# A change to a kernel

A Trainium2 kernel in raw Bass. Each change is traced through the code before it is run; then its result is given, and at the end why.

## The inputs

From the reference program:

~~~python
D_MODEL = 1024
BATCH = 1
SEQ = 128
DEPTH = 2
DEC_BATCH = 1
DEC_SEQ = 256
PAST_LEN = 128
GRID_W = 64
N_RG = (DEPTH + 1) // 2
N_GLA = DEPTH // 2
N_ADA = 6
EPS = 1e-6
D_RNN = D_MODEL
CONV_W = 4
CONV_LEFT = 2
RG_BLOCKS = 16
RG_BW = D_RNN // RG_BLOCKS
RG_C = 8.0
GLA_HEADS = 4
GLA_DK = D_MODEL // 2 // GLA_HEADS
GLA_DV = D_MODEL // GLA_HEADS
GLA_QK = GLA_HEADS * GLA_DK
GLA_V = GLA_HEADS * GLA_DV
GLA_RANK = 16
GLA_TAU = 16.0
GLA_CHUNK = 64
GLA_IN = 2 * GLA_QK + 2 * GLA_V + 2 * GLA_RANK
PEER_HEADS = 8
PEER_NKEYS = 128
PEER_N = PEER_NKEYS * PEER_NKEYS
PEER_DKEY = 256
PEER_HALF = PEER_DKEY // 2
PEER_TOPK = 16
PEER_BLOCK = 128
kernel_name = 'hybrid_rglru_gla_peer_diffusion_step'
~~~

The reference program's inputs, by name, type and shape:

~~~text
x_prompt: float32 [1, 128, 1024]
x_sample: float32 [1, 256, 1024]
state_rglru: float32 [1, 1, 2, 1024]
state_gla: float32 [1, 1, 2, 4, 128, 256]
c: float32 [1, 1024]
c_ctx: float32 [1024]
norm1_g: float32 [2, 1024]
norm2_g: float32 [2, 1024]
ada_w: float32 [2, 1024, 6144]
ada_b: float32 [2, 6144]
peer_wq: float32 [2, 1024, 2048]
peer_k1: float32 [2, 8, 128, 128]
peer_k2: float32 [2, 8, 128, 128]
peer_u: float32 [2, 16384, 1024]
peer_v: float32 [2, 16384, 1024]
rg_w_in: float32 [1, 1024, 2048]
rg_conv_w: float32 [1, 4, 1024]
rg_conv_b: float32 [1, 1024]
rg_wa: float32 [1, 2, 16, 64, 64]
rg_ba: float32 [1, 2, 1024]
rg_wi: float32 [1, 2, 16, 64, 64]
rg_bi: float32 [1, 2, 1024]
rg_lambda: float32 [1, 2, 1024]
rg_w_out: float32 [1, 1024, 1024]
gla_w_in: float32 [1, 1024, 3104]
gla_w_alpha: float32 [1, 2, 16, 512]
gla_b_alpha: float32 [1, 2, 512]
gla_norm_g: float32 [1, 1024]
gla_w_out: float32 [1, 1024, 1024]
final_norm_g: float32 [1024]
~~~

## The kernel

This version passes the check below. Parts that the changes do not touch are left out, as marked.

~~~python
from contextlib import ExitStack
import concourse.bass as bass
from concourse import mybir
P = 128
D = 1024
C = D // P
TP, TS = 128, 256
T = TP + TS
NT = T // P
DEPTH = 2
NMOD = 6
GRID_W = 64
ROWS = TS // GRID_W
EPS_COL = 0
SLABS = 4
SW = 256
PAD_L, PAD_R = 2, 1
WX = T + PAD_L + PAD_R
# ... lines 19 to 21 left out
CH = 64
NCH = T // CH
RANK = 16
TAU = 16.0
PH, NK, TOPK = 8, 128, 16
NEXP = NK * NK
NB = NT * PH
# ... lines 29 to 34 stand in the diff
NEG = -3.0e38
F32 = mybir.dt.float32
U32 = mybir.dt.uint32
# ... lines 38 to 52 left out
PLACE = {item: k for k, item in enumerate(SEQ)}
_more = PLACE["rg_out", 0]
SLOT = [k % (SLABS + 2) if k < _more else (k - _more) % SLABS for k in range(len(SEQ))]
# ... lines 56 to 58 left out
GLA_PLAN = ["g0", "g1", "kt", "g2", "att", "g3", "g4", "u0", "g5", "u1", "g6", "o0", "g7", "n0",
# ... lines 60 to 78 stand in the diff
    with ctx:
        def sb(name, shape, dt=F32):
            return ctx.enter_context(nc.sbuf_tensor(name, shape, dt))
        sems = {}
        def sem(name):
            if name not in sems:
                sems[name] = ctx.enter_context(nc.semaphore(name))
            return sems[name]
        xT = sb("xT", [P, C, T])
        slab = [sb(f"slab{i}", [P, C, SW]) for i in range(SLABS)]
        arena = sb("arena", [P, 8 * AW])
        xtok = sb("xtok", [P, C * WX])
        area = sb("area", [P, 6656])
        keys = sb("keys", [P, 2 * PH * NK])
        vec = sb("vec", [P, V_END])
        ident = sb("ident", [P, P])
        ones = sb("ones", [P, P])
        zrow = sb("zrow", [1, P])
        iota16 = sb("iota16", [P, TOPK])
# ... lines 98 to 102 left out
        lamv = sb("lamv", [P, 5, 2 * C])
# ... lines 104 to 110 stand in the diff
        A = [arena[:, i * AW:(i + 1) * AW] for i in range(8)]
# ... lines 112 to 135 left out
        wal = xtok[0:2 * RANK, 2 * D:3 * D].rearrange("r (d k) -> r d k", d=2)
        zT = small[0:2 * RANK, 0:T]
        ada_rows = small[:, 0:512]
        gdec = small[:, 768:768 + 2 * HEADS * NCH]
        mask = keys[:, 0:8 * CH].bitcast(U32)
        attm = area[:, 2 * C * T:2 * C * T + 8 * CH]
        att2 = keys[:, 8 * CH:8 * CH + NT * HEADS * P].rearrange("p (t h i) -> p t h i", t=NT, h=HEADS)
# ... lines 143 to 153 stand in the diff
        i12 = sb("i12", [P, 2, TOPK])
        posu = sb("posu", [P, TOPK], U32)
        abu = sb("abu", [P, 2, TOPK], U32)
# ... lines 157 to 168 stand in the diff
        wts = [sb(f"wts{i}", [P, TOPK]) for i in range(NT)]
        psum = ctx.enter_context(nc.psum_tensor("psum", [P, 8 * 512], F32))
        bank = [psum[:, i * 512:(i + 1) * 512] for i in range(8)]
        acc = [psum[:, t * D:(t + 1) * D] for t in range(NT)]
        slab_in = [sem(f"slab_in{i}") for i in range(SLABS + 2)]
        u_in = [sem(f"u_in{i}") for i in range(US)]
        v_in = [sem(f"v_in{i}") for i in range(VS)]
        u_free, v_free = sem("u_free"), sem("v_free")
        (vec_in, const_in, x_in, pos_in, bd_in, gla_small_in, mask_in, s0_in) = (
# ... lines 178 to 187 stand in the diff
            def wait_used(k):
                name, j = SEQ[k]
                if name == "ada":
                    sp.wait_ge(sem("ada_used"), j + 1)
                elif name != "gla_in":
                    sp.wait_ge(sem(name + "_mm"), 2 * j + 2)
                elif j < 4:
                    sp.wait_ge(sem("qk_mm"), 2 * j + 2)
                elif j < 8:
                    sp.wait_ge(sem("v_mm"), NT * (j - 3))
                else:
                    sp.wait_ge(sem("g_mm"), 2 * (j - 8) + 2)
            sources = {"rg_in": rg_w_in[0], "rg_out": rg_w_out[0], "gla_in": gla_w_in[0, :, 0:3 * D],
                       "gla_out": gla_w_out[0]}
            def stream(first, end):
                for k in range(first, end):
# ... lines 204 to 208 left out
                    sp.dma_start(slab[SLOT[k]][:, :, :],
                                 w.rearrange("(c p) n -> p c n", p=P)[:, :, n * SW:(n + 1) * SW]
                                 ).then_inc(slab_in[SLOT[k]], 16)
# ... lines 212 to 220 stand in the diff
            wait_used(LAST_IN[SLABS + 1])
            sp.wait_ge(sem("rg_gate_mm"), 32)
            stream_wq(0)
            sp.wait_ge(sem("rg_fin"), 1)
            sp.dma_start(st_rg, rgfin[:, :, :]).then_inc(sem("st_rg_out"), 16)
            stream(PLACE["gla_in", 0], len(SEQ))
            for h in range(HEADS):
                sp.wait_ge(sem("gla_state"), 10 * (h + 1))
                for d in range(2):
                    sp.dma_start(st_gla[d, h], state[h % 2][:, d, d, :]).then_inc(sem(f"st_gla_out{h % 2}"), 16)
            sp.wait_ge(sem("att_used"), 1)
            sp.dma_start(keys[:, :], keys_t[:, 1, :]).then_inc(keys_in, 16)
            for i in range(2):
                sp.wait_ge(sem(f"st_gla_out{i}"), 16 * HEADS)
            stream_wq(1)
            for i in range(4):
                sp.wait_ge(sem("y_ready"), 2 * (i + 1))
                sp.dma_start(y_t[:, 2 * i:2 * i + 2, :], hT[:, 2 * i:2 * i + 2, :]).then_inc(sem("y_out"), 16)
            sp.wait_ge(sem("y_out"), 64)
            sp.wait_ge(sem("st_rg_out"), 16)
        @block.gpsimd
        def _(pool):
            pool.memset(area[:, 0:4 * C * P], 0.0).then_inc(sem("bd_zero"), 1)
            pool.memset(ones[:, :], 1.0).then_inc(sem("ones_set"), 1)
            pool.memset(zrow[:, :], 0.0).then_inc(sem("ones_set"), 1)
            def gathers(layer):
# ... lines 247 to 275 stand in the diff
        def _(act):
# ... lines 277 to 281 left out
            act.activation(cond[:, :, :].rearrange("p c s -> p s c"),
                           vec[:, V_COND:V_COND + 16].rearrange("p (s c) -> p s c", s=2),
# ... lines 284 to 291 stand in the diff
                    for half in range(2):
                        act.dma_start(bd[64 * half:64 * half + 64, 2 * d + kind, :, 64 * half:64 * half + 64],
                                      w[0, d].rearrange("(c two) i j -> two i c j", two=2)[half]).then_inc(bd_in, 16)
            link(act.activation(lamv[:, 0, :], vec[:, V_LAM:V_LAM + 2 * C], ACT.Abs))
            act.activation(lamv[:, 1, :], lamv[:, 0, :], ACT.Exp, scale=-1.0).then_inc(sem("lam_exp"), 1)
            def rows(group):
# ... lines 298 to 300 left out
                act.activation(ada_rows, bank[5 + group % 3], ACT.Copy).then_inc(sem("ada_rows"), 1)
# ... lines 302 to 305 left out
            def deviation(n):
                act.wait_ge(sem("ss_ready"), n + 1)
                act.activation(sd[:, :], bank[4][:, 0:T], ACT.Sqrt, scale=1.0 / D,
                               bias=vec[:, V_EPS:V_EPS + 1]).then_inc(sem("sd_ready"), 1)
# ... lines 310 to 325 left out
            def modulate_for_peer(layer):
# ... lines 327 to 332 left out
                def query(half):
                    act.wait_ge(sem("first_q_mm"), 2 * layer + half + 1)
                    act.activation(qT[half][:, 0:P], bank[6 + half][:, 0:P], ACT.Copy).then_inc(sem("first_q_ev"), 1)
# ... lines 336 to 340 left out
                sample(range(0, 2))
# ... lines 342 to 391 stand in the diff
                    act.activation(xtok[:, g * 512:(g + 1) * 512], bank[4 + g % 2], ACT.Copy
# ... lines 393 to 403 stand in the diff
            rows(0)
            modulate(0)
            act.wait_ge(sem("xpad_zero"), 1)
            for n in range(C):
                act.wait_ge(sem("rg_in_mm"), n + 1)
                act.activation(xpad[:, n, PAD_L:PAD_L + TP], bank[n % 4][:, 0:TP], ACT.Copy)
# ... lines 410 to 412 left out
            for d in range(2):
                if d == 1:
                    rows(2)
                for kind, dst, col in ((0, g_a[d], V_BA), (1, g_i[d], V_BI)):
                    for c in range(C):
                        n = (2 * d + kind) * C + c
                        act.wait_ge(sem("rg_gate_mm"), n + 1)
                        act.activation(dst[:, c, :], bank[n % 4][:, 0:WX], ACT.Sigmoid,
                                       bias=vec[:, col + d * C + c:col + d * C + c + 1]
# ... lines 422 to 485 left out
                    act.wait_ge(sem("kst_used"), 1)
# ... lines 487 to 500 left out
                        act.wait_ge(sem("o_rstd"), h)
# ... lines 502 to 510 left out
        def _(pe):
# ... lines 512 to 563 left out
            def routing(layer):
                for g in range(6):
# ... lines 566 to 569 left out
                    for i in range(4):
                        mm = pe.transpose(bank[4 + g % 2][:, i * P:(i + 1) * P],
                                          hP[:, (g % 2) * 4 + i, (g // 2) * P:(g // 2 + 1) * P], ident[:, :])
                    mm.then_inc(sem("xt_mm"), 1)
            def peer(layer):
                def first_tile():
                    pe.wait_ge(wq_in, 16 * (PH * layer + 1))
                    for half in range(2):
                        for c in range(C):
                            pe.wait_ge(sem("h_ready"), 16 * (2 * layer + 1) + c + 1)
                            mm = pe.matmul(bank[6 + half][:, 0:P], wq_slab[:, c, half * P:(half + 1) * P],
                                           hP[:, c, 0:P], start=(c == 0), stop=(c == C - 1))
                        mm.then_inc(sem("first_q_mm"), 1)
                    for half in range(2):
                        pe.wait_ge(sem("first_q_ev"), 2 * layer + half + 1)
# ... lines 585 to 592 stand in the diff
                                           hP[:, c, t0 * P:T], start=(c == 0), stop=(c == C - 1))
# ... lines 594 to 619 stand in the diff
                pe.wait_ge(sem("h_ready"), 32 * (layer + 1))
                routing(layer)
                queries(0, 1)
                scores(0, 1)
                pe.wait_ge(sem("xt_ev"), 6 * (layer + 1))
                for t in range(NT):
# ... lines 626 to 634 stand in the diff
                        pe.wait_ge(sem("x_ev"), C * (2 * layer + 2) + c - 3)
                    for t in range(NT):
                        mm = pe.transpose(bank[c % 4][:, t * P:(t + 1) * P],
                                          xtok[:, t * D + c * P:t * D + (c + 1) * P], ident[:, :])
                    mm.then_inc(sem("peer_mm"), 1)
# ... lines 640 to 693 left out
                    square_sum(1, n - 5)
            for c in range(3, C):
                square_sum(1, c)
            peer(0)
            pe.wait_ge(gla_small_in, 16)
            for c in range(C):
                pe.wait_ge(sem("h_ready"), 32 + 2 * (c + 1))
                mm = pe.matmul(bank[0][0:2 * RANK, 0:T], wz[:, c, :], hT[:, c, :], start=(c == 0), stop=(c == C - 1))
            mm.then_inc(sem("z_mm"), 1)
            pe.wait_ge(sem("z_ev"), 1)
            pe.wait_ge(gla_small_in, 48)
            for i in range(8):
                if i >= 4:
                    pe.wait_ge(sem("la_ev"), i - 3)
                pe.matmul(bank[(2 + i) % 4][:, 0:T], wal[:, i // 4, (i % 4) * DK:(i % 4 + 1) * DK],
# ... lines 709 to 750 left out
                        pe.wait_ge(sem("att_ev"), t - 1)
# ... lines 752 to 769 left out
                            pe.wait_ge(sem("att_ev"), 3)
# ... lines 771 to 830 left out
        def _(dve):
# ... lines 832 to 852 left out
            def modulation(group):
# ... lines 854 to 863 left out
                ins.then_inc(sem("ada_mod"), 1)
                if group % 3 != 1:
                    part = group % 3 // 2
# ... lines 867 to 872 left out
            def norm(n):
# ... lines 874 to 878 left out
                for a, b, c, width in pieces:
                    if c == 0:
                        link(dve.reciprocal(rstd[:, a:b], sd[:, a:b]))
# ... lines 882 to 916 stand in the diff
                for c in range(C):
                    dve.wait_ge(sem("peer_mm"), C * layer + c + 1)
                    for sgm, (a, b) in enumerate(SEG):
                        ins = dve.scalar_tensor_tensor(xT[:, c, a:b], bank[c % 4][:, a:b],
                                                       mods_of[layer][:, 5 * C + c, sgm:sgm + 1], xT[:, c, a:b],
                                                       ALU.mult, ALU.add)
                    ins.then_inc(sem("x_ev"), 1)
# ... lines 924 to 972 stand in the diff
            dve.memset(A[2][:, 0:C * WPAD], 0.0).then_inc(sem("xpad_zero"), 1)
            for c in range(C):
                dve.wait_ge(sem("rg_in_ev"), c + 1)
                cw = [vec[:, V_CW + c * 4 + j:V_CW + c * 4 + j + 1] for j in range(4)]
                link(dve.tensor_scalar(xr[:, c, :], xpad[:, c, 0:WX], cw[0], vec[:, V_CB + c:V_CB + c + 1], ALU.mult,
                                       ALU.add))
                for j in range(1, 4):
                    ins = dve.scalar_tensor_tensor(xr[:, c, :], xpad[:, c, j:j + WX], cw[j], xr[:, c, :], ALU.mult,
# ... lines 981 to 983 left out
                ins.then_inc(sem("xr_ready"), 1)
            modulation(1)
            modulation(2)
            for d in range(2):
# ... lines 988 to 993 left out
                for c in range(C):
                    for s_, (a, b) in enumerate(((0, TP), (S0, WX))):
                        w_ = slice(a, b) if d == 0 else (slice(b - 1, a - 1, -1) if a else slice(b - 1, None, -1))
                        h0 = vec[:, V_H0 + d * C + c:V_H0 + d * C + c + 1] if s_ else 0.0
                        dve.tensor_tensor_scan(g_i[d][:, c, w_], g_a[d][:, c, w_], g_b[d][:, c, w_], h0, ALU.mult,
                                               ALU.add).then_inc(sem("rg_scan"), 1)
# ... lines 1000 to 1006 left out
            for c in range(0, C, 2):
                cc = slice(c, c + 2)
                link(dve.tensor_tensor(h_sum[:, cc, :], g_i[0][:, cc, :], g_i[1][:, cc, :], ALU.add))
                dve.tensor_tensor(gate_br[:, cc, 0:TP], gate_br[:, cc, 0:TP], h_sum[:, cc, 0:TP], ALU.mult
# ... lines 1011 to 1017 stand in the diff
                    modulation(5)
                dve.wait_ge(sem("rg_out_mm"), c + 1)
                for s_, (a, b) in enumerate(SEG):
                    ins = dve.scalar_tensor_tensor(xT[:, c, a:b], bank[c % 4][:, a:b], mods_of[0][:, 2 * C + c, s_:s_ + 1],
                                                   xT[:, c, a:b], ALU.mult, ALU.add)
                ins.then_inc(sem("x_ev"), 1)
# ... lines 1024 to 1027 left out
            dve.tensor_copy(zT, bank[0][0:2 * RANK, 0:T]).then_inc(sem("z_ev"), 1)
            keep = qin
            link(dve.memset(keep, 1.0))
            for d, col in ((0, 0), (1, CH - 1)):
                ins = dve.memset(keep[:, d * 1536:(d + 1) * 1536].rearrange("p (n i) -> p n i", i=CH)[:, :, col:col + 1],
# ... lines 1033 to 1061 left out
                dve.tensor_tensor(qin[:, halves[d]], la[:, halves[d]], qv, ALU.mult).then_inc(sem("qin_ready"), 1)
            dve.wait_ge(sem("gla_e"), 5)
# ... lines 1064 to 1070 stand in the diff
                dve.wait_ge(sem("att_mm"), t + 1)
                link(dve.memset(attm, 0.0))
                link(dve.copy_predicated(attm, mask, bank[4 + t % 2]))
                for r in (0, CH):
# ... lines 1075 to 1081 stand in the diff
                nonlocal n_u
                st = state[h % 2]
# ... lines 1084 to 1086 left out
                for d, chunks in ((0, (0, 1, 2, 3, 4)), (1, (1, 0, 5, 4, 3))):
                    for i, n in enumerate(chunks):
# ... lines 1089 to 1092 left out
                        if i == 0:
                            ins = dve.tensor_copy(st[:, d, nxt, :], u)
                        else:
                            g = gdec[:, d * 24 + h * NCH + n:d * 24 + h * NCH + n + 1]
                            ins = dve.scalar_tensor_tensor(st[:, d, nxt, :], prev, g, u, ALU.mult, ALU.add)
                        ins.then_inc(sem("gla_state"), 1)
# ... lines 1099 to 1101 left out
            for h in range(HEADS):
                if h + 1 < HEADS:
                    states(h + 1)
                dve.wait_ge(sem("o_ev"), 4 * (h + 1))
# ... lines 1106 to 1112 stand in the diff
                                                  rstd[:, :], ALU.mult, ALU.mult))
                    ins = dve.tensor_tensor(oT[:, c, :], oT[:, c, :], silu_g[:, c, :], ALU.mult)
# ... lines 1115 to 1121 stand in the diff
                                         xT[:, c, 0:TP], ALU.mult, ALU.add)
                xs = xT[:, c, TP:T].rearrange("p (r w) -> p r w", r=ROWS)
                dve.scalar_tensor_tensor(xs, bank[c % 4][:, TP:T].rearrange("p (w r) -> p r w", r=ROWS),
                                         mods_of[1][:, 2 * C + c, 1:2], xs, ALU.mult, ALU.add
# ... lines 1126 to 1168 left out
    keys = np.stack([a["peer_k1"], a["peer_k2"]], axis=2)
    keys = np.ascontiguousarray(keys.transpose(4, 0, 1, 2, 3).reshape(P, DEPTH, 2 * PH * NK))
# ... lines 1171 to 1182 left out
    ins = [nc.dram_tensor("in_" + k, v.shape, mb.dt.from_np(v.dtype), kind="ExternalInput").ap() for k, v in arrays.items()]
# ... lines 1184 to 1192 left out
~~~

## The check

Each version is built for the chip and then run in the instruction-level simulator with its race detector on. The run must end, and the outputs must be finite and agree with the reference within bounds. A version can fail by a data race, a semaphore race, a deadlock, NaN or inf, wrong values, a read of memory that it has not written, or a refusal by the build. The simulator fills memory that was never written with NaN and refuses most reads of bytes that still belong to an earlier tile.

## Change 1, to the kernel above

~~~diff
--- before.py
+++ after.py
@@ -29,6 +29,7 @@
 US, VS, DS = 8, 16, 8
 LAST_PARTS = (range(0, 8), range(8, 12), range(12, 16))
 NSTEP = NB - 1 + len(LAST_PARTS)
+AHEAD = 2
 RG_C = 8.0
 GELU_C = 0.7978845608028654
 AW = 3120
@@ -60,19 +61,15 @@
             "o1", "u2", "n1", "o2", "u3", "n2", "o3", "n3"]
 class Chain:
     def __init__(self, eng, sem):
-        self.eng, self.sem, self.base, self.n = eng, sem, 0, 0
-    def __call__(self, ins, apart=None):
+        self.eng, self.sem, self.n = eng, sem, 0
+    def mark(self, ins):
         self.n += 1
         ins.then_inc(self.sem, 1)
-        self.eng.wait_ge(self.sem, self.base + self.n)
-        if apart:
-            apart(self.eng)
-    def enter(self, rounds_before, per_round):
-        self.start, self.per, self.n = self.base + self.n, per_round, 0
-        self.base = self.start + rounds_before * per_round
-    def leave(self, rounds):
-        assert self.n == self.per, (self.n, self.per)
-        self.base, self.n = self.start + rounds * self.per, 0
+        return self.n
+    def need(self, n):
+        self.eng.wait_ge(self.sem, n)
+    def __call__(self, ins):
+        self.need(self.mark(ins))
 def build(nc, x_t, pos_t, vecs, ident_d, mask_d, iota_d, keys_t, ada_w, peer_wq, peer_u, peer_v, rg_w_in,
           rg_wa, rg_wi, rg_w_out, gla_w_in, w_alpha, state_gla, gla_w_out, y_t, st_rg, st_gla):
     ctx = ExitStack()
@@ -104,7 +101,6 @@
         dec4 = sb("dec4", [P, 2 * C])
         ndec8 = sb("ndec8", [P, 2 * C])
         rgfin = sb("rgfin", [P, 2, C])
-        wz = sb("wz", [P, C, 2 * RANK])
         small = sb("small", [P, 2 * T + 2 * HEADS * NCH])
         slab += [keys[:, :].rearrange("p (c n) -> p c n", c=C),
                  area[:, 4 * C * P + 512:4 * C * P + 512 + C * SW].rearrange("p (c n) -> p c n", c=C)]
@@ -143,11 +139,14 @@
         ubuf = [arena[:, i * D:(i + 1) * D] for i in range(US)]
         vbuf = [arena[:, (US + i) * D:(US + i + 1) * D] for i in range(VS)]
         hP = cols(area)
-        score_sb = area[:, C * T:C * T + NT * 2 * NK].rearrange("p (t n k) -> p t n k", t=NT, n=2)
+        score_sb = [[area[:, o:o + NT * NK].rearrange("p (t k) -> p t k", t=NT) for o in (C * T, C * T + NT * NK)],
+                    [arena[:, 24 * D:24 * D + NT * NK].rearrange("p (t k) -> p t k", t=NT), sb("score1", [P, NT, NK])]]
         wq_slab = area[:, 3840:3840 + C * SW].rearrange("p (c n) -> p c n", c=C)
         qT = [area[:, 5888 + i * T:5888 + (i + 1) * T] for i in range(2)]
         diag = [sb(f"diag{i}", [P, P]) for i in range(DS)]
         work = sb("work", [P, 2 * NK])
+        wz = work[:, :].rearrange("p (c n) -> p c n", c=C)
+        flag = sb("flag", [P, 1])
         cand, cand2 = sd[:, 0:TOPK * TOPK], rstd[:, 0:TOPK * TOPK]
         v12 = sb("v12", [P, 2, TOPK])
         i12u = sb("i12u", [P, 2, TOPK], U32)
@@ -157,12 +156,12 @@
         ab = sb("ab", [P, 2, TOPK])
         onehot = small[:, 0:2 * TOPK * TOPK]
         e12 = sb("e12", [P, 2, TOPK])
-        sc = [sb(f"sc{i}", [P, TOPK]) for i in range(NT)]
-        nmax = [sb(f"nmax{i}", [P, 1]) for i in range(NT)]
-        esum = [sb(f"esum{i}", [P, 1]) for i in range(NT)]
-        rz = [sb(f"rz{i}", [P, 1]) for i in range(NT)]
-        ex = [sb(f"ex{i}", [P, TOPK]) for i in range(NT)]
-        idx = [sb(f"idx{i}", [P, TOPK], U32) for i in range(NT)]
+        sc = [sb(f"sc{i}", [P, TOPK]) for i in range(4)]
+        nmax = [sb(f"nmax{i}", [P, 1]) for i in range(4)]
+        esum = [sb(f"esum{i}", [P, 1]) for i in range(4)]
+        rz = [sb(f"rz{i}", [P, 1]) for i in range(4)]
+        ex = [sb(f"ex{i}", [P, TOPK]) for i in range(4)]
+        idx = [sb(f"idx{i}", [P, TOPK], U32) for i in range(4)]
         dots = [sb(f"dots{i}", [P, TOPK]) for i in range(NT)]
         inner = [sb(f"inner{i}", [P, TOPK]) for i in range(NT)]
         tanh = [sb(f"tanh{i}", [P, TOPK]) for i in range(NT)]
@@ -178,10 +177,8 @@
             sem(n) for n in ("vec_in", "const_in", "x_in", "pos_in", "bd_in", "gla_small_in", "mask_in", "s0_in"))
         keys_in, wq_in = sem("keys_in"), sem("wq_in")
         SEG = [(0, TP), (TP, T)]
-        def apart(eng):
-            eng.sem_inc(sem("waited"), 1)
-        def parts(last, t):
-            return LAST_PARTS if last and t == NT - 1 else (range(TOPK),)
+        def parts(b):
+            return LAST_PARTS if b == NB - 1 else (range(TOPK),)
         block = ctx.enter_context(nc.Block())
         @block.sync
         def _(sp):
@@ -212,9 +209,9 @@
             def stream_wq(layer):
                 src = peer_wq[layer].rearrange("(c p) n -> p c n", p=P)
                 sp.dma_start(wq_slab, src[:, :, 0:SW]).then_inc(wq_in, 16)
-                with sp.Fori(1, PH) as h:
+                for h in range(1, PH):
                     sp.wait_ge(sem("q_mm"), h * 2 + 2 * PH * layer)
-                    sp.dma_start(wq_slab, src[:, :, bass.ds(h * SW, SW)]).then_inc(wq_in, 16)
+                    sp.dma_start(wq_slab, src[:, :, h * SW:(h + 1) * SW]).then_inc(wq_in, 16)
             stream(0, PLACE["gla_in", 0])
             wait_used(LAST_IN[SLABS])
             sp.dma_start(keys[:, :], keys_t[:, 0, :]).then_inc(keys_in, 16)
@@ -247,29 +244,24 @@
                 u_rows = peer_u.rearrange("l n d -> (l n) d")
                 v_rows = peer_v.rearrange("l n d -> (l n) d")
                 pool.wait_ge(sem("h_ready"), 32 * (layer + 1))
-                pool.sem_inc(u_free, US)
-                pool.sem_inc(v_free, VS)
-                ur = layer * (US + NB * TOPK)
-                vr = layer * (VS + NB * TOPK)
-                def head(h, last=False):
-                    for t in range(NT):
-                        pool.wait_ge(sem("idx_ready"), h * NT + (layer * NB + t + 1))
-                        for part in parts(last, t):
-                            for j in part:
-                                pool.wait_ge(u_free, h * (NT * TOPK) + (ur + t * TOPK + j + 1))
-                                pool.sem_inc(sem("pool_waited"), 1)
-                                pool.indirect_dma_start(
-                                    ubuf[j % US], None, u_rows,
-                                    bass.IndirectOffsetOnAxis(ap=idx[t][:, j:j + 1], axis=0)).then_inc(u_in[j % US], 16)
-                            for j in part:
-                                pool.wait_ge(v_free, h * (NT * TOPK) + (vr + t * TOPK + j + 1))
-                                pool.sem_inc(sem("pool_waited"), 1)
-                                pool.indirect_dma_start(
-                                    vbuf[j], None, v_rows,
-                                    bass.IndirectOffsetOnAxis(ap=idx[t][:, j:j + 1], axis=0)).then_inc(v_in[j], 16)
-                with pool.Fori(0, PH - 1) as h:
-                    head(h)
-                head(PH - 1, last=True)
+                for b in range(NB):
+                    pool.wait_ge(sem("idx_ready"), layer * NB + b + 1)
+                    rows = idx[b % 4]
+                    for part in parts(b):
+                        for j in part:
+                            n = (layer * NB + b) * TOPK + j
+                            if n >= US:
+                                pool.wait_ge(u_free, n - US + 1)
+                            pool.indirect_dma_start(
+                                ubuf[n % US], None, u_rows,
+                                bass.IndirectOffsetOnAxis(ap=rows[:, j:j + 1], axis=0)).then_inc(u_in[n % US], 16)
+                        for j in part:
+                            n = (layer * NB + b) * TOPK + j
+                            if n >= VS:
+                                pool.wait_ge(v_free, n - VS + 1)
+                            pool.indirect_dma_start(
+                                vbuf[n % VS], None, v_rows,
+                                bass.IndirectOffsetOnAxis(ap=rows[:, j:j + 1], axis=0)).then_inc(v_in[n % VS], 16)
             gathers(0)
             gathers(1)
         @block.scalar
@@ -284,8 +276,6 @@
                            ACT.Silu).then_inc(sem("cond_ready"), 1)
             act.dma_start(ident[:, :], ident_d).then_inc(const_in, 16)
             act.dma_start(iota16[:, :], iota_d).then_inc(const_in, 16)
-            act.dma_start(wz[:, :, :], gla_w_in[0].rearrange("(c p) n -> p c n", p=P)[:, :, 3 * D:3 * D + 2 * RANK]
-                          ).then_inc(gla_small_in, 16)
             act.wait_ge(sem("bd_zero"), 1)
             for kind, w in enumerate((rg_wa, rg_wi)):
                 for d in range(2):
@@ -342,50 +332,29 @@
                 query(1)
                 for half in range(2):
                     act.wait_ge(sem("first_s_mm"), 2 * layer + half + 1)
-                    act.activation(score_sb[:, 0, half, :], bank[6 + half][:, 0:NK], ACT.Copy
+                    act.activation(score_sb[0][half][:, 0, :], bank[6 + half][:, 0:NK], ACT.Copy
                                    ).then_inc(sem("first_s_ev"), 1)
                 sample(range(2, C))
             def peer(layer):
-                ib, vr = layer * NB, layer * (VS + NB * TOPK)
                 def queries(h, t0=0):
                     for half in range(2):
-                        act.wait_ge(sem("q_mm"), h * 2 + (2 * PH * layer + half + 1))
+                        act.wait_ge(sem("q_mm"), 2 * (PH * layer + h) + half + 1)
                         act.activation(qT[half][:, t0 * P:T], bank[6 + half][:, t0 * P:T], ACT.Copy
                                        ).then_inc(sem("q_ev"), 1)
                 def scores(h, t0=0):
+                    if h >= 2:
+                        act.wait_ge(sem("idx_ready"), layer * NB + (h - 1) * NT)
                     for half in range(2):
-                        act.wait_ge(sem("s_mm"), h * 2 + (2 * PH * layer + half + 1))
-                        act.activation(score_sb[:, t0:NT, half, :],
+                        act.wait_ge(sem("s_mm"), 2 * (PH * layer + h) + half + 1)
+                        act.activation(score_sb[h % 2][half][:, t0:NT, :],
                                        bank[6 + half][:, t0 * NK:NT * NK].rearrange("p (t k) -> p t k", k=NK), ACT.Copy
                                        ).then_inc(sem("s_ev"), 1)
-                def exps(t):
-                    act.activation(ex[t][:, :], sc[t][:, :], ACT.Exp, bias=nmax[t][:, 0:1],
-                                   accum_out=esum[t][:, 0:1]).then_inc(sem("exp_ready"), 1)
-                def head(h, last=False):
-                    for t in range(NT):
-                        blk = h * NT + t
-                        for i, part in enumerate(parts(last, t)):
-                            p = slice(part[0], part[-1] + 1)
-                            act.wait_ge(sem("inner_ready"), blk + (layer * NSTEP + i + 1))
-                            act.activation(tanh[t][:, p], inner[t][:, p], ACT.Tanh, scale=GELU_C
-                                           ).then_inc(sem("tanh_ready"), 1)
-                            act.wait_ge(sem("w_ready"), blk + (layer * NSTEP + i + 1))
-                            for j in part:
-                                act.wait_ge(v_free, blk * TOPK + (vr + j + 1 + VS - DS))
-                                act.activation(diag[j % DS][:, :], ident[:, :], ACT.Copy,
-                                               scale=wts[t][:, j:j + 1]).then_inc(sem("diag_ready"), 1)
-                        if last and t >= 1:
-                            total(t - 1)
-                        if last and t == NT - 1:
-                            return
-                        act.wait_ge(sem("idx_ready"), blk + (ib + 2))
-                        exps((t + 1) % NT)
-                        if t == 0 and not last:
-                            queries(h + 1)
-                        if t == 1 and not last:
-                            scores(h + 1)
+                def exps(b):
+                    act.wait_ge(sem("idx_ready"), layer * NB + b + 1)
+                    act.activation(ex[b % 4][:, :], sc[b % 4][:, :], ACT.Exp, bias=nmax[b % 4][:, 0:1],
+                                   accum_out=esum[b % 4][:, 0:1]).then_inc(sem("exp_ready"), 1)
                 def total(t):
-                    act.wait_ge(v_free, vr + VS + (NB - NT + t + 1) * TOPK)
+                    act.wait_ge(v_free, (layer * NB + NB - NT + t + 1) * TOPK)
                     act.activation(xtok[:, t * D:(t + 1) * D], acc[t], ACT.Copy).then_inc(sem("acc_ev"), 1)
                 for g in range(6):
                     act.wait_ge(sem("xt_mm"), 6 * layer + g + 1)
@@ -393,11 +362,33 @@
                                    ).then_inc(sem("xt_ev"), 1)
                 queries(0, 1)
                 scores(0, 1)
-                act.wait_ge(sem("idx_ready"), ib + 1)
                 exps(0)
-                with act.Fori(0, PH - 1) as h:
-                    head(h)
-                head(PH - 1, last=True)
+                exps(1)
+                for b in range(NB):
+                    h, t = divmod(b, NT)
+                    if t == 0 and h + 1 < PH:
+                        queries(h + 1)
+                    for i, part in enumerate(parts(b)):
+                        p = slice(part[0], part[-1] + 1)
+                        act.wait_ge(sem("inner_ready"), layer * NSTEP + b + i + 1)
+                        act.activation(tanh[t][:, p], inner[t][:, p], ACT.Tanh, scale=GELU_C
+                                       ).then_inc(sem("tanh_ready"), 1)
+                        act.wait_ge(sem("w_ready"), layer * NSTEP + b + i + 1)
+                        for j in part:
+                            n = (layer * NB + b) * TOPK + j
+                            if j == 8 and t == 0 and h + 1 < PH:
+                                scores(h + 1)
+                            if n >= DS:
+                                act.wait_ge(v_free, n - DS + 1)
+                            act.activation(diag[j % DS][:, :], ident[:, :], ACT.Copy,
+                                           scale=wts[t][:, j:j + 1]).then_inc(sem("diag_ready"), 1)
+                    if b + AHEAD < NB:
+                        exps(b + AHEAD)
+                    if layer == 0 and b == NB - 1:
+                        act.dma_start(wz, gla_w_in[0].rearrange("(c p) n -> p c n", p=P)[:, :, 3 * D:3 * D + 2 * RANK]
+                                      ).then_inc(gla_small_in, 16)
+                    if h == PH - 1 and t >= 1:
+                        total(t - 1)
                 total(NT - 1)
             squares(0)
             deviation(0)
@@ -585,8 +576,8 @@
                         pe.matmul(bank[6 + half][:, 0:P], qT[half][:, 0:P], keys[:, half * NK:(half + 1) * NK],
                                   start=True, stop=True).then_inc(sem("first_s_mm"), 1)
                 def queries(h, t0=0):
-                    pe.wait_ge(wq_in, h * 16 + 16 * (PH * layer + 1))
-                    pe.wait_ge(sem("s_ev"), h * 2 + 2 * PH * layer)
+                    pe.wait_ge(wq_in, 16 * (PH * layer + h + 1))
+                    pe.wait_ge(sem("s_ev"), 2 * (PH * layer + h))
                     for half in range(2):
                         for c in range(C):
                             mm = pe.matmul(bank[6 + half][:, t0 * P:T], wq_slab[:, c, half * P:(half + 1) * P],
@@ -594,26 +585,12 @@
                         mm.then_inc(sem("q_mm"), 1)
                 def scores(h, t0=0):
                     for half in range(2):
-                        pe.wait_ge(sem("q_ev"), h * 2 + (2 * PH * layer + half + 1))
+                        pe.wait_ge(sem("q_ev"), 2 * (PH * layer + h) + half + 1)
+                        o = (2 * h + half) * NK
                         for t in range(t0, NT):
                             mm = pe.matmul(bank[6 + half][:, t * P:(t + 1) * P], qT[half][:, t * P:(t + 1) * P],
-                                           keys[:, bass.ds(h * (2 * NK) + half * NK, NK)], start=True, stop=True)
+                                           keys[:, o:o + NK], start=True, stop=True)
                         mm.then_inc(sem("s_mm"), 1)
-                def head(h, last=False):
-                    for t in range(NT):
-                        blk = h * NT + t
-                        for j in range(TOPK):
-                            pe.wait_ge(v_in[j], blk * 16 + 16 * (layer * NB + 1))
-                            pe.wait_ge(sem("diag_ready"), blk * TOPK + (layer * NB * TOPK + j + 1))
-                            for half in range(2):
-                                mm = pe.matmul(acc[t][:, half * 512:(half + 1) * 512], diag[j % DS][:, :],
-                                               vbuf[j][:, half * 512:(half + 1) * 512], start=False, stop=True,
-                                               skip_group_check=True)
-                            mm.then_inc(v_free, 1)
-                        if t == 0 and not last:
-                            queries(h + 1)
-                        if t == 1 and not last:
-                            scores(h + 1)
                 pe.wait_ge(keys_in, 16 * (layer + 1))
                 first_tile()
                 pe.wait_ge(sem("first_s_ev"), 2 * (layer + 1))
@@ -626,9 +603,21 @@
                     for half in range(2):
                         pe.matmul(acc[t][:, half * 512:(half + 1) * 512], zrow[0:1, :],
                                   zrow[0:1, 0:1].to_broadcast([1, 512]), start=True, stop=True, skip_group_check=True)
-                with pe.Fori(0, PH - 1) as h:
-                    head(h)
-                head(PH - 1, last=True)
+                for b in range(NB):
+                    h, t = divmod(b, NT)
+                    if t == 0 and h + 1 < PH:
+                        queries(h + 1)
+                    for j in range(TOPK):
+                        if j == 8 and t == 0 and h + 1 < PH:
+                            scores(h + 1)
+                        n = (layer * NB + b) * TOPK + j
+                        pe.wait_ge(v_in[n % VS], 16 * (n // VS + 1))
+                        pe.wait_ge(sem("diag_ready"), n + 1)
+                        for half in range(2):
+                            mm = pe.matmul(acc[t][:, half * 512:(half + 1) * 512], diag[j % DS][:, :],
+                                           vbuf[n % VS][:, half * 512:(half + 1) * 512], start=False, stop=True,
+                                           skip_group_check=True)
+                        mm.then_inc(v_free, 1)
                 pe.wait_ge(sem("acc_ev"), NT * (layer + 1))
                 for c in range(C):
                     if c >= 4:
@@ -882,35 +871,48 @@
                     dve.tensor_tensor(xn[:, c:c + width, a:b], xT[:, c:c + width, a:b],
                                       rstd[:, a:b].unsqueeze(1).to_broadcast([P, width, b - a]), ALU.mult
                                       ).then_inc(sem("xn_ready"), 1)
-            def top16(vals, spare, out_v, out_i):
-                link(dve.max(out_v[:, 0:8], vals), apart)
-                dve.max_index(out_i[:, 0:8], out_v[:, 0:8], vals)
-                link(dve.match_replace(spare, out_v[:, 0:8], vals, NEG), apart)
-                link(dve.max(out_v[:, 8:16], spare), apart)
-                return dve.max_index(out_i[:, 8:16], out_v[:, 8:16], spare)
-            def choose(layer, q):
-                for half in range(2):
-                    r = slice(half * NK, (half + 1) * NK)
-                    link(top16(score_sb[:, q, half, :], work[:, r], v12[:, half, :], i12u[:, half, :]), apart)
-                link(dve.tensor_tensor(cand[:, :].rearrange("p (a b) -> p a b", a=TOPK),
-                                       v12[:, 0, :].unsqueeze(2).to_broadcast([P, TOPK, TOPK]),
-                                       v12[:, 1, :].unsqueeze(1).to_broadcast([P, TOPK, TOPK]), ALU.add))
-                dve.tensor_scalar(i12[:, 0, :], i12u[:, 0, :], float(NK * layer), None, ALU.add)
-                dve.tensor_copy(i12[:, 1, :], i12u[:, 1, :])
-                link(top16(cand[:, :], cand2[:, :], sc[q], posu))
+            def top16(two):
+                marks = [link.mark(dve.max(v[:, 0:8], vals)) for vals, room, v, i in two]
+                for m, (vals, room, v, i) in zip(marks, two):
+                    link.need(m)
+                    dve.max_index(i[:, 0:8], v[:, 0:8], vals)
+                marks = [link.mark(dve.match_replace(room, v[:, 0:8], vals, NEG)) for vals, room, v, i in two]
+                second = []
+                for m, (vals, room, v, i) in zip(marks, two):
+                    link.need(m)
+                    second.append(link.mark(dve.max(v[:, 8:16], room)))
+                for m, (vals, room, v, i) in zip(second, two):
+                    link.need(m)
+                    last = link.mark(dve.max_index(i[:, 8:16], v[:, 8:16], room))
+                return last
+            def row_tops(b):
+                h, t = divmod(b, NT)
+                link.need(top16([(score_sb[h % 2][half][:, t, :], work[:, half * NK:(half + 1) * NK], v12[:, half, :],
+                                  i12u[:, half, :]) for half in range(2)]))
+            def choose(layer, b):
+                q = b % 4
+                made = link.mark(dve.tensor_tensor(cand[:, :].rearrange("p (a b) -> p a b", a=TOPK),
+                                                   v12[:, 0, :].unsqueeze(2).to_broadcast([P, TOPK, TOPK]),
+                                                   v12[:, 1, :].unsqueeze(1).to_broadcast([P, TOPK, TOPK]), ALU.add))
+                link.mark(dve.tensor_scalar(i12[:, 0, :], i12u[:, 0, :], float(NK * layer), None, ALU.add))
+                link.mark(dve.tensor_copy(i12[:, 1, :], i12u[:, 1, :]))
+                link.need(made)
+                link.need(top16([(cand[:, :], cand2[:, :], sc[q], posu)]))
+                link.mark(dve.tensor_scalar(abu[:, 0, :], posu[:, :], 4, None, ALU.logical_shift_right))
+                link(dve.tensor_scalar(abu[:, 1, :], posu[:, :], 15, None, ALU.bitwise_and))
+                cast = link.mark(dve.tensor_copy(ab[:, :, :], abu[:, :, :]))
                 dve.tensor_scalar(nmax[q][:, :], sc[q][:, 0:1], -1.0, None, ALU.mult)
-                dve.tensor_scalar(abu[:, 0, :], posu[:, :], 4, None, ALU.logical_shift_right)
-                link(dve.tensor_scalar(abu[:, 1, :], posu[:, :], 15, None, ALU.bitwise_and))
-                link(dve.tensor_copy(ab[:, :, :], abu[:, :, :]))
+                link.need(cast)
                 oh = onehot[:, :].rearrange("p (h j a) -> p h j a", h=2, j=TOPK)
                 link(dve.tensor_tensor(oh, ab[:, :, :].unsqueeze(3).to_broadcast([P, 2, TOPK, TOPK]),
                                        iota16[:, :].unsqueeze(1).unsqueeze(1).to_broadcast([P, 2, TOPK, TOPK]),
                                        ALU.is_equal))
                 link(dve.tensor_tensor(oh, oh, i12[:, :, :].unsqueeze(2).to_broadcast([P, 2, TOPK, TOPK]), ALU.mult))
                 link(dve.tensor_reduce(e12[:, :, :], oh, AX_X, ALU.add))
-                dve.scalar_tensor_tensor(idx[q][:, :], e12[:, 0, :], float(NK), e12[:, 1, :], ALU.mult, ALU.add
-                                         ).then_inc(sem("idx_ready"), 1)
-            CHOOSE = 18
+                if b >= 4:
+                    dve.wait_ge(v_free, (layer * NB + b - 3) * TOPK)
+                link(dve.scalar_tensor_tensor(idx[q][:, :], e12[:, 0, :], float(NK), e12[:, 1, :], ALU.mult, ALU.add))
+                dve.memset(flag[:, :], 0.0).then_inc(sem("idx_ready"), 1)
             def residual_peer(layer):
                 if layer == 0:
                     dve.wait_ge(sem("acc_ev"), NT)
@@ -924,49 +926,46 @@
                 if layer == 0:
                     dve.memset(wal, 0.0).then_inc(sem("wal_zero"), 1)
             def peer(layer):
-                ub, vb, sb_ = layer * (US + NB * TOPK), layer * (VS + NB * TOPK), 2 * PH * layer
-                def head(h, last=False):
-                    for t in range(NT):
-                        blk = h * NT + t
-                        for i, part in enumerate(parts(last, t)):
-                            p = slice(part[0], part[-1] + 1)
-                            for j in part:
-                                dve.wait_ge(u_in[j % US], blk * 32 + 16 * (layer * 2 * NB + j // US + 1))
-                                dve.scalar_tensor_tensor(ubuf[j % US], ubuf[j % US], 1.0, xtok[:, t * D:(t + 1) * D],
-                                                         ALU.mult, ALU.mult, accum_out=dots[t][:, j:j + 1]
-                                                         ).then_inc(u_free, 1)
-                            dve.wait_ge(u_free, blk * TOPK + (ub + US + part[-1] + 1))
-                            link(dve.tensor_tensor(inner[t][:, p], dots[t][:, p], dots[t][:, p], ALU.mult))
-                            link(dve.tensor_scalar(inner[t][:, p], inner[t][:, p], 0.044715, 1.0, ALU.mult, ALU.add))
-                            dve.tensor_tensor(inner[t][:, p], inner[t][:, p], dots[t][:, p], ALU.mult
-                                              ).then_inc(sem("inner_ready"), 1)
-                            if i == 0:
-                                dve.wait_ge(sem("exp_ready"), blk + (layer * NB + 1))
-                                link(dve.reciprocal(rz[t][:, :], esum[t][:, :]))
-                                link(dve.tensor_scalar(ex[t][:, :], ex[t][:, :], rz[t][:, 0:1], 0.5, ALU.mult,
-                                                       ALU.mult))
-                            link(dve.tensor_tensor(ex[t][:, p], ex[t][:, p], dots[t][:, p], ALU.mult))
-                            dve.wait_ge(sem("tanh_ready"), blk + (layer * NSTEP + i + 1))
-                            dve.wait_ge(v_free, blk * TOPK + (vb + VS - TOPK))
-                            dve.scalar_tensor_tensor(wts[t][:, p], tanh[t][:, p], 1.0, ex[t][:, p], ALU.add, ALU.mult
-                                                     ).then_inc(sem("w_ready"), 1)
-                        if last and t == NT - 1:
-                            return
-                        if t == 0:
-                            dve.wait_ge(sem("s_ev"), h * 2 + (sb_ + 2))
-                            apart(dve)
-                        if t == NT - 1:
-                            dve.wait_ge(sem("s_ev"), h * 2 + (sb_ + 4))
-                            apart(dve)
-                        choose(layer, (t + 1) % NT)
                 dve.wait_ge(sem("first_s_ev"), 2 * (layer + 1))
+                row_tops(0)
                 choose(layer, 0)
+                dve.wait_ge(sem("s_ev"), 2 * PH * layer + 2)
+                row_tops(1)
+                choose(layer, 1)
                 dve.wait_ge(sem("xt_ev"), 6 * (layer + 1))
-                with dve.Fori(0, PH - 1) as h:
-                    link.enter(h, NT * (CHOOSE + 5))
-                    head(h)
-                    link.leave(PH - 1)
-                head(PH - 1, last=True)
+                for b in range(NB):
+                    h, t = divmod(b, NT)
+                    q = b % 4
+                    ahead = b + AHEAD
+                    for i, part in enumerate(parts(b)):
+                        p = slice(part[0], part[-1] + 1)
+                        for j in part:
+                            n = (layer * NB + b) * TOPK + j
+                            dve.wait_ge(u_in[n % US], 16 * (n // US + 1))
+                            dve.scalar_tensor_tensor(ubuf[n % US], ubuf[n % US], 1.0, xtok[:, t * D:(t + 1) * D],
+                                                     ALU.mult, ALU.mult, accum_out=dots[t][:, j:j + 1]
+                                                     ).then_inc(u_free, 1)
+                        dve.wait_ge(u_free, (layer * NB + b) * TOPK + part[-1] + 1)
+                        link(dve.tensor_tensor(inner[t][:, p], dots[t][:, p], dots[t][:, p], ALU.mult))
+                        link(dve.tensor_scalar(inner[t][:, p], inner[t][:, p], 0.044715, 1.0, ALU.mult, ALU.add))
+                        dve.tensor_tensor(inner[t][:, p], inner[t][:, p], dots[t][:, p], ALU.mult
+                                          ).then_inc(sem("inner_ready"), 1)
+                        if i == 0:
+                            dve.wait_ge(sem("exp_ready"), layer * NB + b + 1)
+                            link(dve.reciprocal(rz[q][:, :], esum[q][:, :]))
+                            link(dve.tensor_scalar(ex[q][:, :], ex[q][:, :], rz[q][:, 0:1], 0.5, ALU.mult,
+                                                   ALU.mult))
+                        link(dve.tensor_tensor(ex[q][:, p], ex[q][:, p], dots[t][:, p], ALU.mult))
+                        if ahead < NB:
+                            dve.wait_ge(sem("s_ev"), 2 * (PH * layer + ahead // NT + 1))
+                            row_tops(ahead)
+                        dve.wait_ge(sem("tanh_ready"), layer * NSTEP + b + i + 1)
+                        if layer * NB + b >= 3:
+                            dve.wait_ge(v_free, (layer * NB + b - 2) * TOPK)
+                        dve.scalar_tensor_tensor(wts[t][:, p], tanh[t][:, p], 1.0, ex[q][:, p], ALU.add, ALU.mult
+                                                 ).then_inc(sem("w_ready"), 1)
+                    if ahead < NB:
+                        choose(layer, ahead)
                 residual_peer(layer)
             norm(0)
             modulation(0)
@@ -1011,7 +1010,7 @@
                                   ).then_inc(sem("hg_ready"), 1)
                 dve.tensor_tensor(gate_br[:, cc, TP:T], gate_br[:, cc, TP:T], h_sum[:, cc, S0:WX], ALU.mult
                                   ).then_inc(sem("hg_ready"), 1)
-            dve.memset(work[:, 0:1], 0.0).then_inc(sem("rg_fin"), 1)
+            dve.memset(flag[:, :], 0.0).then_inc(sem("rg_fin"), 1)
             modulation(4)
             for c in range(C):
                 if c == 4:
@@ -1064,7 +1063,7 @@
             dve.wait_ge(sem("qin_ready"), 2)
             dve.wait_ge(sem("kin_ready"), 2)
             dve.wait_ge(sem("kst_ready"), 2)
-            dve.memset(work[:, 0:1], 0.0).then_inc(sem("kst_used"), 1)
+            dve.memset(flag[:, :], 0.0).then_inc(sem("kst_used"), 1)
             link(dve.memset(att2, 0.0))
             dve.wait_ge(mask_in, 16)
             for t in range(NT):
@@ -1075,7 +1074,7 @@
                     link(dve.tensor_tensor(att2[r:r + CH, t, :, r:r + CH],
                                            attm[r:r + CH, 0:256].rearrange("p (h i) -> p h i", h=HEADS),
                                            attm[r:r + CH, 256:512].rearrange("p (h i) -> p h i", h=HEADS), ALU.add))
-                dve.memset(work[:, 0:1], 0.0).then_inc(sem("att_ev"), 1)
+                dve.memset(flag[:, :], 0.0).then_inc(sem("att_ev"), 1)
             dve.wait_ge(s0_in, 16)
             n_u = 0
             def states(h):
@@ -1106,7 +1105,7 @@
                 dve.wait_ge(sem("g_ev"), 8)
                 dve.wait_ge(sem("o_sd"), h + 1)
                 link(dve.reciprocal(rstd[:, :], sd[:, :]))
-                dve.memset(work[:, 0:1], 0.0).then_inc(sem("o_rstd"), 1)
+                dve.memset(flag[:, :], 0.0).then_inc(sem("o_rstd"), 1)
                 for v2 in range(2):
                     c = 2 * h + v2
                     link(dve.scalar_tensor_tensor(oT[:, c, :], oT[:, c, :], vec[:, V_GNG + c:V_GNG + c + 1],
@@ -1115,7 +1114,7 @@
                 ins.then_inc(sem("og_ready"), 1)
                 if h == HEADS - 1:
                     dve.wait_ge(sem("og_ready"), HEADS)
-                    dve.memset(work[:, 0:1], 0.0).then_inc(sem("att_used"), 1)
+                    dve.memset(flag[:, :], 0.0).then_inc(sem("att_used"), 1)
             for c in range(C):
                 dve.wait_ge(sem("gla_out_mm"), c + 1)
                 dve.scalar_tensor_tensor(xT[:, c, 0:TP], bank[c % 4][:, 0:TP], mods_of[1][:, 2 * C + c, 0:1],
~~~

### Trace

1. The hunks in order.
 - `AHEAD = 2` is new. `Chain` loses `base`, `enter`, `leave` and `apart`, and gains `mark` and `need`.
 - The `wz` tile goes and becomes a view of `work`. `score_sb` becomes two buffer pairs. `flag` is new, and `sc`, `nmax`, `esum`, `rz`, `ex`, `idx` grow from 3 to 4 slots.
 - `parts(b)` replaces `parts(last, t)`. The sync loop is unrolled.
 - Pool: unrolled, with no `sem_inc` credit on `u_free` and `v_free`.
 - Act: the `wz` DMA moves to layer 0, block 23. `scores` gains an `idx_ready` wait, and `exps` runs two blocks ahead.
 - PE: unrolled, with `scores(h+1)` at j = 8 of t = 0.
 - DVE: `top16` interleaves two halves; `choose` is split into `row_tops` and `choose`; `idx_ready` now sits on a `flag` memset.
 - Five memsets of `work` become memsets of `flag`.

2. Space and extents. `arena` has 8·3120 = 24960 columns; `24 * D` = 24576, plus 384 ends exactly at 24960. `vbuf[15]` ends at 24576, so nothing overlaps it. In `area`, scores fill 3072..3840, `wq_slab` starts at 3840, and `qT` ends at 6656. `wz` is 8·32 = 256 columns, all of `work`. Net growth is under 1 KiB (`score1` 1536 B plus about 210 B, less 1024 B); the total cannot be formed from the printed lines.

3. The arena tail was the end of `A[7]`. Could it be live when act writes `score_sb[1][0]`? `scores(1)` waits on `s_mm`, from a PE that waited `h_ready` for the layer, the same gate that lets gathers overwrite the rest of `A[7]`. The next writers, in the recurrent layer that follows, come after `row_tops(23)` by way of `w_ready` and the accumulator chain. A left-out tensor using only the tail cannot be seen.

4. `Chain`. `mark` counts up and `need(n)` waits for n, so a later `need` covers all earlier marks. In `top16`, every `max` is needed before its `max_index`; all `max` waits precede the `match_replace` calls; each second `max` needs its replacement, and each last `max_index` its second `max`. `row_tops` needs the final mark. In `choose`, the two `i12` writes are marked before later needs, and `abu[:, 0]` is covered by the `link` on `abu[:, 1]`. The unmarked first `max_index` and the `nmax` write sit ahead of several later completed and waited instructions on VectorE; the Trainium skill's VectorE page describes a flush before the next operation and says one intervening operation removes the stale read.

5. Credit arithmetic. Without the added US and VS, `u_free` and `v_free` are pure consumption counts.
 - Pool at n = 8 waits `u_free` ≥ 1; n = 16 waits `v_free` ≥ 1; the last, n = 767, waits ≥ 760 and ≥ 752.
 - `u_in[n % 8]` waits 16·(n//8+1): n = 0 gives 16, n = 8 gives 32, n = 767 gives 1536. `v_in` at n = 767 waits 768. One DMA at a time is in flight per slot, so no count can be met by another transfer.
 - `total(t)` waits (24·layer+21+t+1)·16, which is 352 for layer 0, t = 0: block 21 is finished.
 - `diag` at n waits n − 7, matching eight slots.

6. Slot reuse. `idx[b % 4]` is rewritten by `choose(b)` after `v_free` ≥ (24·layer+b−3)·16. At b = 4 that is 16: PE has consumed every row of block 0, whose gathers therefore completed, and DVE has already waited for its u rows. Layer 1 with b < 4 still reaches the same wait only for b ≥ 4, but `residual_peer(0)` waited `acc_ev`, which follows all layer 0 consumption. `wts[t]` waits (b−2)·16, i.e. block b−3 done. `ex[q]` is rewritten by `exps(b+2)` after act saw `w_ready` of b−2. `sc` and `nmax` are rewritten after DVE saw `exp_ready` of b−4.

7. Score buffers. `scores(h)` writes pair h % 2, last read for head h−2. Act waits `idx_ready` ≥ 24·layer+(h−1)·3: h = 2 gives 3, so blocks 0..2 were chosen; h = 7 gives 18, so head 5's block 17 was. In layer 1, h = 0 and 1 follow all of layer 0. DVE reads block `ahead` after `s_ev` ≥ 2·(8·layer + ahead//3 + 1): block 2 needs 2, block 3 needs 4, block 23 needs 16. Tile 0 of head 0 is gated by `first_s_ev`.

8. Is there a cycle? First trip, b = 0: act `queries(1)` waits `q_mm`, which PE raises at the start of block 0 once `wq_in` is 32; sync sends that after `q_mm` 2. PE j 0..7 needs diags 0..7, which act issues before its own `scores(1)`; both then meet at j = 8. Act b = 0 `exps(2)` waits `idx_ready` 3, given by `choose(2)` after `w_ready` 1. DVE b = 1 `row_tops(3)` waits `s_ev` 4, which needs only act and PE in block 0.

9. Middle trip, b = 10: `row_tops(12)` needs head 4 scores, made by act and PE in block 9 at j = 8; act has `w_ready` 10 by then. `choose(12)` waits `v_free` ≥ 144, block 8 finished; its v rows were issued before the u rows of block 9. Act at block 8 waits on nothing from DVE block 10. Last trip, b = 23: three parts use `inner_ready` 24, 25, 26, matching NSTEP = 26; `ahead` = 25 skips the lookahead. Pool issues 8 u, 8 v, then 4 and 4, in an order DVE and PE consume. No cycle closes.

10. Banks. `acc` holds 0..5, and queries and scores use 6 and 7. `queries(h+1)` waits `s_ev` for head h, and `scores` wait `q_ev`; act reads each after `q_mm` or `s_mm`. `total(0)` reads banks 0 and 1 while PE writes 4 and 5.

11. `wz` inside `work`. Act issues the DMA at layer 0, b = 23 after `w_ready` 26. The last `work` access, `row_tops(23)` at b = 21, ended with a `need`. Layer 1 rewrites `work` only after `z_ev`, hence after PE read `wz`. The printed memsets of column 0 went to `flag`, so none corrupts it.

12. Could `pe.wait_ge(gla_small_in, 16)` be met by one of the other two transfers in the 48? The printed `wal_zero` suggests these fill `wal`, which lies in `xtok` rows that the peer stage holds, so they would follow the residual; their issue lines are left out. The `wz` transfer is issued before `total(1)`, `total(2)`, the transposes and the residual. No printed line waits for it before the others are issued, so a residual ambiguity remains. Moving the load shortens the margin but does not reverse the issue order.

13. `idx_ready` after the memset: `link` waits for the index write first, then `flag` increments. Pool therefore sees finished indices. `flag` is written by DVE alone and read by none.

14. Weighing. No count is off, no cycle closes, and each reuse has a printed wait. The riskiest new access is the `wz` DMA into `work`, closed against DVE by act's wait on `w_ready`; the shared `gla_small_in` count is the remaining doubt, with a semaphore race as its form. The forecast is a pass.

Verdict before the run: it passes the check (chance of passing: 79 in 100).

### Result

The version failed with a semaphore race.

~~~text
SemaphoreRace: Activation (I-7701) increments semaphore 137:gla_small_in from 16 to 32 and is not ordered after PE (I-11569)'s wait for it >= 16, which can be met by Activation (I-7674) (incremented it to 16) and also by this update: on hardware the wait may pass after either.
~~~

## Why change 1 failed

Another version passed the same check. Against the failing version:

~~~diff
--- before.py
+++ after.py
@@ -386,7 +386,7 @@
                         exps(b + AHEAD)
                     if layer == 0 and b == NB - 1:
                         act.dma_start(wz, gla_w_in[0].rearrange("(c p) n -> p c n", p=P)[:, :, 3 * D:3 * D + 2 * RANK]
-                                      ).then_inc(gla_small_in, 16)
+                                      ).then_inc(sem("wz_in"), 16)
                     if h == PH - 1 and t >= 1:
                         total(t - 1)
                 total(NT - 1)
@@ -684,13 +684,13 @@
             for c in range(3, C):
                 square_sum(1, c)
             peer(0)
-            pe.wait_ge(gla_small_in, 16)
+            pe.wait_ge(sem("wz_in"), 16)
             for c in range(C):
                 pe.wait_ge(sem("h_ready"), 32 + 2 * (c + 1))
                 mm = pe.matmul(bank[0][0:2 * RANK, 0:T], wz[:, c, :], hT[:, c, :], start=(c == 0), stop=(c == C - 1))
             mm.then_inc(sem("z_mm"), 1)
             pe.wait_ge(sem("z_ev"), 1)
-            pe.wait_ge(gla_small_in, 48)
+            pe.wait_ge(gla_small_in, 32)
             for i in range(8):
                 if i >= 4:
                     pe.wait_ge(sem("la_ev"), i - 3)
~~~

The printed wait `pe.wait_ge(gla_small_in, 16)` is meant to prove that `wz` has landed. The later `pe.wait_ge(gla_small_in, 48)` shows that two more 16-counts go to the same semaphore. They are likely the loads of `wal`.

The message names the pair. Activation I-7674 raises the count to 16 and is likely the moved `wz` transfer. Activation I-7701 raises it from 16 to 32 and is ordered neither after PE I-11569's wait for 16 nor after the increment by I-7674. Either can therefore satisfy that wait.

The change issues `wz` in `if layer == 0 and b == NB - 1`, so it may still be in flight when the next transfer starts. The wait itself also stood in the passing kernel. The printed difference is that `wz` was issued there near the start of Activation's program. The printed lines do not show the ordering that the checker accepted.

The repair gives `wz` its own `sem("wz_in")` and lowers the other wait from 48 to 32. One transfer then meets one wait, which is a cure.

The rule is the message's. The Trainium skill's DMA page agrees: completion is not FIFO per issuing engine, and two DMAs in flight on one semaphore can pass a wait early. On a chip PE could thus read old `work` bytes as `wz`. That was not run.

The trace in hindsight. Step 12 stood at the fault and let it go. It asked whether `pe.wait_ge(gla_small_in, 16)` could be met by another transfer. It noted that no printed line waits for `wz` before the others are issued, then closed with "Moving the load shortens the margin but does not reverse the issue order." That took issue order and elapsed work as a substitute for completion order, which the DMA page denies.

The printed 16 and 48 on one semaphore, with `wz` now issued late, showed that a count of 16 no longer named one transfer. `dve.memset(wal, 0.0).then_inc(sem("wal_zero"), 1)` runs in `residual_peer` after DVE's wait for the last `peer_mm`. Loads of `wal` gated there would therefore have nothing printed to place them after PE's wait or after the completion of the `wz` transfer.

Step 14 named a semaphore race as the remaining doubt and still forecast a pass. The counts in step 5, such as 760, 752, 352 and 768, recount correctly. Step 10 has a harmless slip: Activation calls `total(0)` at the end of block 22, when PE may still be writing banks 2 and 3, not 4 and 5; banks 0 and 1 are finished either way.

To carry over. When a DMA that shares a semaphore with other DMAs is moved later, check that each later increment is ordered after the wait for the smaller count or after the increments that this wait counts, since issue order on one queue does not make that count name one transfer.
